# A change to a kernel

A Trainium2 kernel in Tile for eight cores. Each change is traced through the code before it is run; then its result is given, and at the end why.

## The inputs

From the reference program:

~~~python
D_MODEL = 2048
BATCH = 1
SEQ = 256
DEPTH = 2
CHUNK = 64
N_MIXERS = 2
D_FF = 4 * D_MODEL
NORM_EPS = 1e-6
HGRN_EXPAND = 128
HGRN_HEADS = D_MODEL // HGRN_EXPAND
HGRN_DF = HGRN_HEADS * HGRN_EXPAND
HGRN_DV = D_MODEL // HGRN_HEADS
GLA_HEADS = 4
GLA_KEY_DIM = D_MODEL // 2
GLA_VALUE_DIM = D_MODEL
GLA_DK = GLA_KEY_DIM // GLA_HEADS
GLA_DV = GLA_VALUE_DIM // GLA_HEADS
GLA_GATE_RANK = 16
GLA_GATE_NORMALIZER = 16.0
N_HGRN_LAYERS = (DEPTH + 1) // 2
N_GLA_LAYERS = DEPTH // 2
kernel_name = "hybrid_hgrn2_gla_sqrelu_sandwich"
_drawn_inputs = setup_float32
def setup_float32(seed: int = 0) -> dict:
    key = jax.random.key(0)
    ks = jax.random.split(key, 20)
    nrm = lambda k, shape, s: jax.random.normal(k, shape, jnp.float32) * s
    gain = lambda k, shape: 1.0 + 0.02 * jax.random.normal(k, shape, jnp.float32)
    hgrn_in = 3 * HGRN_DF + D_MODEL
    gla_in = 2 * GLA_KEY_DIM + 2 * GLA_VALUE_DIM + GLA_GATE_RANK
    return {
        "x": jax.random.normal(ks[0], (BATCH, SEQ, D_MODEL), jnp.float32),
        "norm_mix_pre": gain(ks[1], (DEPTH, D_MODEL)),
        "norm_mix_post": gain(ks[2], (DEPTH, D_MODEL)),
        "norm_mlp_pre": gain(ks[3], (DEPTH, D_MODEL)),
        "norm_mlp_post": gain(ks[4], (DEPTH, D_MODEL)),
        "hgrn_w_in": nrm(ks[5], (N_HGRN_LAYERS, D_MODEL, hgrn_in), D_MODEL ** -0.5),
        "hgrn_lb_logits": nrm(ks[6], (DEPTH + 1, HGRN_DF), 0.1),
        "hgrn_norm": gain(ks[7], (N_HGRN_LAYERS, HGRN_DV)),
        "hgrn_w_out": nrm(ks[8], (N_HGRN_LAYERS, D_MODEL, D_MODEL), D_MODEL ** -0.5),
        "gla_w_in": nrm(ks[9], (N_GLA_LAYERS, D_MODEL, gla_in), D_MODEL ** -0.5),
        "gla_w_gk": nrm(ks[10], (N_GLA_LAYERS, GLA_GATE_RANK, GLA_KEY_DIM), GLA_GATE_RANK ** -0.5),
        "gla_b_gk": nrm(ks[11], (N_GLA_LAYERS, GLA_KEY_DIM), 0.1),
        "gla_norm": gain(ks[12], (N_GLA_LAYERS, GLA_DV)),
        "gla_w_out": nrm(ks[13], (N_GLA_LAYERS, D_MODEL, D_MODEL), D_MODEL ** -0.5),
        "mlp_w_up": nrm(ks[14], (DEPTH, D_MODEL, D_FF), D_MODEL ** -0.5),
        "mlp_w_down": nrm(ks[15], (DEPTH, D_FF, D_MODEL), D_FF ** -0.5),
    }
def setup_float32(seed=0):
    import zlib
    import numpy as np
    out = dict(_drawn_inputs(seed))
    spreads = {}
    factors = {'norm_mlp_pre': 2.724,
     'norm_mlp_post': 3.076,
     'hgrn_lb_logits': 6.56,
     'gla_norm': 44.984,
     'norm_mix_post': 2.803,
     'hgrn_norm': 2.83,
     'gla_b_gk': 3.546}
    for name, (base, spread) in spreads.items():
        noise = np.random.default_rng([zlib.crc32(name.encode()), seed]).standard_normal(out[name].shape)
        drawn = base * np.exp(spread * noise) if base else spread * noise
        out[name] = __import__('jax').numpy.asarray(drawn.astype(out[name].dtype))
    for name, factor in factors.items():
        out[name] = (out[name] * factor).astype(out[name].dtype)
    return out
def setup_inputs():
    return {k: jnp.asarray(v).astype(jnp.bfloat16) for k, v in setup_float32(0).items()}
~~~

## The kernel

This version passes the check below.

~~~python
import math
import numpy as np
import ml_dtypes
import concourse.bass as bass
import concourse.tile as tile
from concourse.masks import make_identity
from concourse import mybir
ALL = ("core_a", "core_b", "hbm")
F32 = mybir.dt.float32
BF16 = mybir.dt.bfloat16
A = mybir.AluOpType
ACT = mybir.ActivationFunctionType
ET = mybir.EngineType
D = 2048
KT = 16
KP = 17
EPS = 1e-6
GROUPS = [list(range(8))]
LEVELS = [1, 2, 4, 8, 16, 32, 64]
CLIP = -40.0
def input_shard_spec():
    return {
        "hgrn_lb_logits": (None, ALL),
        "hgrn_w_out": (None, ALL, None),
        "gla_w_gk": (None, None, ("core_a", "core_b")),
        "gla_b_gk": (None, ("core_a", "core_b")),
        "gla_norm": (None, "hbm"),
        "gla_w_out": (None, ALL, None),
        "mlp_w_up": (None, None, ALL),
        "mlp_w_down": (None, ALL, None),
    }
def _masks():
    t = np.arange(128)
    m = np.zeros((128, 7, 64), np.float32)
    for li, s in enumerate(LEVELS):
        odd = t[(t // s) % 2 == 1]
        for c, i in enumerate(odd):
            j = t[(t // (2 * s) == i // (2 * s)) & ((t // s) % 2 == 0)]
            m[j, li, c] = 1.0
    return m.reshape(128, 448).astype(ml_dtypes.bfloat16)
class K:
    pass
def kernel(tc, ins, outs):
    nc = tc.nc
    out = outs[0]
    pid_sp = nc.sync.partition_id()
    pid_pool = nc.gpsimd.partition_id()
    nc.scalar.preload_act_table_set("natural_log_exp_and_others")
    import contextlib
    es = contextlib.ExitStack()
    with es:
        P = es.enter_context(tc.sbuf_pool(name="persist", bufs=1))
        W = es.enter_context(tc.tile_pool(name="wts", bufs=1))
        T = es.enter_context(tc.tile_pool(name="tmp", bufs=2))
        PS = es.enter_context(tc.psum_pool(name="psum", bufs=1))
        es.enter_context(tc.manual_schedule(engines={ET.PE, ET.SP}))
        def mm_bank(name="mm"):
            return PS.tile([128, 512], F32, name=name, tag="mm", bufs=4)
        def att_bank(name="att"):
            return PS.tile([128, 512], F32, name=name, tag="att", bufs=3)
        def st_bank(name="st"):
            return PS.tile([128, 512], F32, name=name, tag="st", bufs=1)
        def order(inst, dep):
            info = mybir.DependencyInfo(mybir.DependencyClass.NoSync, mybir.DependencyReason.DATA)
            tc.add_manual_dep(inst.ins, dep.ins.name, info, reason="order")
        zero = P.tile([128, 512], BF16, name="zero")
        nc.vector.memset(zero[:], 0.0)
        def warm(n):
            wb = att_bank("warm")
            for _ in range(n):
                nc.tensor.matmul(wb[:], lhsT=zero[:, 0:128], rhs=zero[:], start=True, stop=True, skip_group_check=True)
        warm(14)
        x = ins["x"]
        xin = []
        def load_x(hf):
            t = W.tile([128, D], BF16, name=f"xin{hf}", tag=f"dn_{hf}")
            nc.sync.dma_start(out=t[:], in_=x[0, hf * 128:(hf + 1) * 128, :])
            xin.append(t)
        load_x(0)
        identb = P.tile([128, 128], BF16, name="identb")
        make_identity(nc, identb[:])
        nw = P.tile([128, 128], BF16, name="nw")
        misc = P.tile([128, 128], BF16, name="misc")
        nc.vector.memset(misc[:], 0.0)
        keys = ("norm_mix_pre", "norm_mix_post", "norm_mlp_pre", "norm_mlp_post")
        def load_norm(eng, n):
            eng.dma_start(out=nw[n * 32:(n + 1) * 32, :], in_=ins[keys[n]][:, :].rearrange("l (k p) -> (l k) p", p=128))
        load_norm(nc.sync, 0)
        nc.gpsimd.dma_start(out=misc[0:6, :], in_=ins["hgrn_lb_logits"][:, :].rearrange("l (h p) -> (l h) p", p=128))
        nc.gpsimd.dma_start(out=misc[6:7, :], in_=ins["hgrn_norm"][:, :])
        nc.gpsimd.dma_start(out=misc[7:9, :], in_=ins["gla_norm"][:, :].rearrange("o (h p) -> (o h) p", p=128))
        nc.gpsimd.dma_start(out=misc[9:11, :], in_=ins["gla_b_gk"][:, :].rearrange("o (h p) -> (o h) p", p=128))
        for n in range(1, 4):
            load_norm(nc.gpsimd, n)
        masks_d = nc.inline_tensor(_masks(), name="lvl_masks")
        masks = P.tile([128, 448], BF16, name="masks")
        nc.gpsimd.dma_start(out=masks[:], in_=masks_d[:])
        wgk = P.tile([128, 256], BF16, name="wgk")
        nc.vector.memset(wgk[:], 0.0)
        nc.gpsimd.dma_start(out=wgk[0:16, :], in_=ins["gla_w_gk"][0, :, :])
        ident = P.tile([128, 128], F32, name="ident")
        nc.gpsimd.tensor_copy(ident[:], identb[:])
        ones = P.tile([128, 128], F32, name="ones")
        nc.vector.memset(ones[:], 1.0)
        onesb = P.tile([128, 128], BF16, name="onesb")
        nc.vector.memset(onesb[:], 1.0)
        epst = P.tile([128, 1], F32, name="epst")
        nc.vector.memset(epst[:], EPS)
        c40 = P.tile([128, 1], F32, name="c40")
        nc.vector.memset(c40[:], -CLIP)
        def col_w(wt, base_cols, npieces, name, slot, ncols=256, off=None, L=None):
            ap = wt[0, :, :].rearrange("(k p) f -> p k f", p=128)
            t = W.tile([128, KT, ncols], BF16, name=name, tag=slot)
            step = KT // npieces
            for i in range(npieces):
                src = ap[:, i * step:(i + 1) * step, off if off is not None else bass.ds(base_cols, ncols)]
                if L is None:
                    nc.sync.dma_start(out=t[:, i * step:(i + 1) * step, :], in_=src)
                else:
                    L.add(t[:, i * step:(i + 1) * step, :], src)
            return t
        def after(insts, dep):
            if dep is None:
                return
            info = mybir.DependencyInfo(mybir.DependencyClass.Sync, mybir.DependencyReason.DATA)
            for i in insts:
                tc.add_manual_dep(i.ins, dep.ins.name, info, reason="dma turn")
        wi = ins["hgrn_w_in"]
        w1 = {}
        for key, base in (("f", 2048), ("q", 0), ("v", 4096), ("g", 6144)):
            w1[key] = col_w(wi, pid_sp * 256 + base, 4 if key == "f" else 2, f"w1{key}", f"in_{key}")
            if key == "f":
                load_x(1)
        class Loads:
            def __init__(self):
                self.q = []
            def add(self, dst, src):
                self.q.append((dst, src))
            def go(self, n, dep=None):
                for dst, src in self.q[:n]:
                    after([nc.sync.dma_start(out=dst, in_=src)], dep)
                self.q = self.q[n:]
        def load_out(L, wt, name):
            t = W.tile([128, 2, D], BF16, name=name, tag="wout")
            L.add(t[:], wt[0, :, :].rearrange("(k p) f -> p k f", p=128))
            return t
        def load_up(L, l):
            tiles = []
            ap = ins["mlp_w_up"][l, :, :].rearrange("(k p) f -> p k f", p=128)
            for j in range(4):
                t = W.tile([128, 4, 1024], BF16, name=f"up{l}_{j}", tag=f"up_{j}")
                for h in range(2):
                    L.add(t[:, 2 * h:2 * h + 2, :], ap[:, j * 4 + 2 * h:j * 4 + 2 * h + 2, :])
                tiles.append(t)
            return tiles
        def load_down(L, l):
            tiles = []
            ap = ins["mlp_w_down"][l, :, :].rearrange("(k p) f -> p k f", p=128)
            for j in range(4):
                t = W.tile([128, 8, 512], BF16, name=f"dn{l}_{j}", tag=f"dn_{j}")
                for h in range(2):
                    L.add(t[:, 4 * h:4 * h + 4, :], ap[:, 4 * h:4 * h + 4, j * 512:(j + 1) * 512])
                tiles.append(t)
            return tiles
        WN = P.tile([128, 128], F32, name="WN")
        MS = P.tile([128, 16], F32, name="MS")
        Hs = [P.tile([128, KT, 16], F32, name=f"H{hf}") for hf in range(2)]
        def wn(n, l):
            return WN[:, n * 32 + l * 16:n * 32 + (l + 1) * 16]
        ptm = PS.tile([128, 1024], BF16, name="ptm", tag="st", bufs=1)
        nc.tensor.transpose(ptm[:, 0:32], nw[0:32, :], identb[0:32, 0:32])
        WA = P.tile([128, 32], F32, name="WA")
        with tc.high_priority():
            wa_copy = nc.vector.tensor_copy(WA[:], ptm[:, 0:32])
        def late_consts():
            pt = PS.tile([128, 1024], BF16, name="ptc", tag="st", bufs=1)
            nc.tensor.transpose(pt[:, 128:256], misc[:], identb[:])
            nc.vector.tensor_copy(MS[:], pt[:, 128:144])
            lg = MS[:, 0:6].rearrange("p (l h) -> p h l", h=2)
            nc.vector.tensor_reduce(mx[:], lg, axis=mybir.AxisListType.X, op=A.max)
            nc.vector.tensor_tensor(le[:], lg, mx[:].unsqueeze(2).broadcast_to([128, 2, 3]), op=A.subtract)
            nc.scalar.activation(le[:], le[:], ACT.Exp)
            nc.vector.tensor_reduce(lsum[:], le[:], axis=mybir.AxisListType.X, op=A.add)
            nc.vector.reciprocal(lsum[:], lsum[:])
            nc.vector.tensor_tensor(lb[:], le[:, :, 0], lsum[:], op=A.mult)
            nc.vector.tensor_scalar(oml[:], lb[:], -1.0, 1.0, op0=A.mult, op1=A.add)
        def late_weights():
            pt = PS.tile([128, 1024], BF16, name="ptw", tag="st", bufs=1)
            nc.tensor.transpose(pt[:, 0:128], nw[:], identb[:])
            nc.vector.tensor_copy(WN[:], pt[:, 0:128])
            for l in range(2):
                nc.gpsimd.tensor_tensor(WW[:, l * 16:(l + 1) * 16], wn(1, l), wn(2, l), op=A.mult)
        WW = P.tile([128, 32], F32, name="WW")
        lb = P.tile([128, 2], F32, name="lb")
        oml = P.tile([128, 2], F32, name="oml")
        mx = P.tile([128, 2], F32, name="mx")
        le = P.tile([128, 2, 3], F32, name="le")
        lsum = P.tile([128, 2], F32, name="lsum")
        def power(o, i, scale, p):
            l = T.tile([128, 256], F32, name="rsl", tag="rsl")
            n = 1
            for d in i.shape[1:]:
                n *= d
            lv = l[:, 0:n]
            if len(i.shape) == 3:
                lv = lv.rearrange("p (a b) -> p a b", b=i.shape[2])
            nc.scalar.activation(lv, i, ACT.Ln, bias=epst[:], scale=scale)
            return nc.scalar.activation(o, lv, ACT.Exp, scale=p)
        def rsqrt(o, i, scale):
            return power(o, i, scale, -0.5)
        hn0 = []
        def x_norm(hf):
            xt = xin[hf]
            ss = T.tile([128, 2], F32, name=f"xss{hf}")
            jk = W.tile([128, 2048], F32, name=f"xjunk{hf}", tag=["dn_2", "up_2"][hf])
            junk, junk2 = jk[:, 0:1024], jk[:, 1024:2048]
            i1 = nc.scalar.activation(junk, xt[:, 0:1024], ACT.Square, accum_out=ss[:, 0:1])
            if hf == 0:
                nc.vector.scalar_tensor_tensor(junk2, xt[:, 1024:2048], 1.0, xt[:, 1024:2048], op0=A.mult, op1=A.mult, accum_out=ss[:, 1:2])
            else:
                i2 = nc.scalar.activation(junk2, xt[:, 1024:2048], ACT.Square, accum_out=ss[:, 1:2])
                order(i1, ini.ea)
                order(i2, ini.ea)
            s1 = T.tile([128, 1], F32, name=f"xs1{hf}")
            i3 = nc.vector.tensor_tensor(s1[:], ss[:, 0:1], ss[:, 1:2], op=A.add)
            if hf == 1:
                order(i3, ini.ev)
            rs = T.tile([128, 1], F32, name=f"xrs{hf}")
            rsqrt(rs[:], s1[:], 1.0 / D)
            dg = T.tile([128, 128], BF16, name="xdiag", tag="xdiag")
            nc.vector.tensor_scalar(dg[:], identb[:], rs[:], None, op0=A.mult)
            return dg
        def x_flip(hf, dg):
            hn = P.tile([128, KP, 128], BF16, name=f"hn0_{hf}")
            for g in range(4):
                pb = mm_bank("ptx")
                for k in range(4):
                    kt = g * 4 + k
                    nc.tensor.matmul(pb[:, k * 128:(k + 1) * 128], lhsT=xin[hf][:, kt * 128:(kt + 1) * 128], rhs=dg[:], start=True, stop=True, skip_group_check=True)
                if g != 1:
                    ini.ev = nc.vector.tensor_tensor(hn[:, g * 4:g * 4 + 4, :], pb[:].rearrange("p (k t) -> p k t", t=128), WA[:, g * 4:g * 4 + 4].unsqueeze(2).broadcast_to([128, 4, 128]), op=A.mult)
                else:
                    for k in range(4):
                        kt = g * 4 + k
                        ini.ea = nc.scalar.activation(hn[:, kt, :], pb[:, k * 128:(k + 1) * 128], ACT.Copy, scale=WA[:, kt:kt + 1])
            hn0.append(hn)
        ini = K()
        xs0 = x_norm(0)
        x_flip(0, xs0)
        warm(3)
        sel = P.tile([128, 16], BF16, name="sel")
        nc.gpsimd.tensor_copy(sel[:], identb[:, bass.ds(pid_pool * 16, 16)])
        def own_rows():
            pxo = st_bank("pxo")
            for hf in range(2):
                for kt in range(KT):
                    c = hf * 256 + kt * 16
                    nc.tensor.matmul(pxo[:, c:c + 16], lhsT=xin[hf][:, kt * 128:(kt + 1) * 128], rhs=sel[:], start=True, stop=True, skip_group_check=True)
            for hf in range(2):
                nc.scalar.activation(Hs[hf][:], pxo[:, hf * 256:(hf + 1) * 256].rearrange("p (k t) -> p k t", t=16), ACT.Copy)
        HN = [P.tile([128, 8, KP, 16], BF16, name=f"HN{hf}") for hf in range(2)]
        RECV = [P.tile([128, 8, KP, 16], BF16, name=f"RECV{hf}") for hf in range(2)]
        def all_to_all(hf, send, n=KT):
            dst, src = RECV[hf][:, :, 0:n, :], send[:, :, 0:n, :]
            with tc.collective(replica_groups=GROUPS, shared_outs=[RECV[hf][:]], sems=1, stream=f"a2a{hf}") as cc:
                inc = cc.remote_dma_broadcast_einops(
                    dst.rearrange("p r k t -> p r (k t)"), src.rearrange("p r k t -> p r (k t)"),
                    remote_sem=cc.sems[0], rearrange="R p S f -> S p R f")
                cc.wait_inc(cc.sems[0], inc, acquire=[RECV[hf][:]])
        def all_gather(hf, mine, n=KT):
            with tc.collective(replica_groups=GROUPS, shared_outs=[HN[hf][:]], sems=1, stream=f"ag{hf}") as cc:
                inc = cc.remote_dma_broadcast_einops(
                    HN[hf][:, :, 0:n, :].rearrange("p r k t -> p r (k t)"), mine[:, 0:n, :].rearrange("p k t -> p (k t)"),
                    remote_sem=cc.sems[0], repeat="R p f -> S p R f")
                cc.wait_inc(cc.sems[0], inc, acquire=[HN[hf][:]])
        def proj_T(wt, rhs, c0, ncols, name, pb=None, p0=0):
            pb = pb or mm_bank(name)
            nm = ncols // 128
            for m in range(nm):
                for k in range(KT):
                    nc.tensor.matmul(pb[:, p0 + m * 128:p0 + (m + 1) * 128], lhsT=wt[:, k, c0 + m * 128:c0 + (m + 1) * 128], rhs=rhs(k),
                                     start=(k == 0), stop=(k == KT - 1), skip_group_check=True)
            return pb
        def proj_tok(wt, rhs, ncols, name, pb=None, c0=0):
            pb = pb or mm_bank(name)
            for k in range(KT):
                nc.tensor.matmul(pb[:, c0:c0 + ncols], lhsT=rhs(k), rhs=wt[:, k, 0:ncols], start=(k == 0), stop=(k == KT - 1), skip_group_check=True)
            return pb
        KQL = [P.tile([128, 7, 2, 128], BF16, name=f"KQL{hf}") for hf in range(2)]
        def sig_from(x):
            r = T.tile([128, 256], F32, name="xc", tag="xc", bufs=3)
            nc.scalar.activation(r[:], x, ACT.Relu, bias=c40[:])
            e = T.tile([128, 256], F32, name="se", tag="se")
            nc.scalar.activation(e[:], r[:], ACT.Exp, scale=-1.0, bias=c40[:])
            nc.scalar.activation(e[:], e[:], ACT.Ln, bias=1.0)
            s = T.tile([128, 256], F32, name="sg", tag="sg", bufs=2)
            nc.scalar.activation(s[:], e[:], ACT.Exp, scale=-1.0)
            return r, s
        def blk(ap, s, which):
            return ap.rearrange("p h (n e s) -> p h n e s", e=2, s=s)[:, :, :, which, :]
        def new_kq(a):
            a.KQ = T.tile([128, 2, 2, 128], F32, name="kq", tag="kq")
            a.SP = T.tile([128, 2, 2, 128], F32, name="sp", tag="sp")
            nc.gpsimd.memset(a.SP[:, :, 0, :], 1.0)
        def pat(ap, off, dims):
            return bass.AP(ap.tensor, ap.offset + off, [list(ap.ap[0])] + dims)
        def decay_levels(hf, at):
            kq, sp = at.KQ[:], at.SP[:]
            at.KL = KQL[hf]
            at.KQb = T.tile([128, 2, 2, 128], BF16, name="kqb", tag="kqb")
            nc.scalar.activation(at.KQb[:], kq, ACT.Copy)
            first = None
            for li, s in enumerate(LEVELS):
                nb = 64 // s
                for h in range(2):
                    two = [[128 + s, 2], [2 * s, nb], [1, s]]
                    i = nc.vector.tensor_tensor(pat(at.KL[:, li], 128 * h, [[s, 2], [2 * s, nb], [1, s]]), pat(kq, 256 * h, two), pat(sp, 256 * h, two), op=A.mult)
                    if first is None:
                        first = i
                for h in range(2):
                    two = [[128 + s, 2], [2 * s, nb], [1, s]]
                    tot = [[-s, 2], [2 * s, nb], [0, s]]
                    nc.vector.tensor_tensor(pat(sp, 256 * h, two), pat(sp, 256 * h, two), pat(sp, 256 * h + 128 + 2 * s - 1, tot), op=A.mult)
            at.X = T.tile([128, 2, 128], BF16, name="xlev", tag=f"xlev{hf}", bufs=1)
            at.xi = nc.vector.tensor_tensor(at.X[:], at.KQ[:, :, hf, :], at.SP[:, :, hf, :], op=A.mult)
            return first
        def scores(hf, at, prev, nu):
            at.MG, at.MD, at.MX = [], [], []
            gd = att_bank("gd")
            for u in range(nu):
                g = att_bank("g")
                dts = [u] if nu == 2 else [0, 1]
                for li in range(7):
                    for n, d in enumerate(dts):
                        s = LEVELS[li]
                        kl = at.KL[:, li, d, :] if li else at.KQb[:, d, 0, :]
                        nc.tensor.matmul(g[:, li * 64:(li + 1) * 64], lhsT=kl, rhs=at.KL[:, li, d, :].rearrange("p (n e s) -> p n e s", e=2, s=s)[:, :, 1, :],
                                         start=(n == 0), stop=(n == len(dts) - 1), skip_group_check=True)
                for n, d in enumerate(dts):
                    nc.tensor.matmul(gd[:, u * 128:(u + 1) * 128], lhsT=at.KQb[:, d, 0, :], rhs=at.KQb[:, d, 1, :],
                                     start=(n == 0), stop=(n == len(dts) - 1), skip_group_check=True)
                if hf == 1:
                    for n, d in enumerate(dts):
                        nc.tensor.matmul(gd[:, 256 + u * 128:256 + (u + 1) * 128], lhsT=prev.X[:, d, :], rhs=at.X[:, d, :],
                                         start=(n == 0), stop=(n == len(dts) - 1), skip_group_check=True)
                mg = T.tile([128, 448], BF16, name="mg", tag="mg")
                nc.vector.tensor_tensor(mg[:], g[:, 0:448], masks[:], op=A.mult)
                at.MG.append(mg)
            md = T.tile([128, nu, 128], BF16, name="md", tag="md")
            nc.vector.tensor_tensor(md[:], gd[:, 0:nu * 128].rearrange("p (u t) -> p u t", u=nu),
                                    ident[:].unsqueeze(1).broadcast_to([128, nu, 128]), op=A.mult)
            at.MD = md
            if hf == 1:
                mxx = T.tile([128, nu, 128], BF16, name="mxx", tag="mxx")
                nc.scalar.activation(mxx[:], gd[:, 256:256 + nu * 128].rearrange("p (u t) -> p u t", u=nu), ACT.Copy)
                at.MX = mxx
        def attn_out(hf, at, prev, nu):
            ob = mm_bank("oT")
            for e in range(2):
                u = e if nu == 2 else 0
                o = ob[:, e * 128:(e + 1) * 128]
                vs = at.v[:, e * 128:(e + 1) * 128]
                nc.tensor.matmul(o, lhsT=vs, rhs=at.MD[:, u, :], start=True, stop=False, skip_group_check=True)
                for li, s in enumerate(LEVELS):
                    oo = o.rearrange("p (n e s) -> p n e s", e=2, s=s)[:, :, 1, :]
                    last = hf == 0 and li == 6
                    nc.tensor.matmul(oo, lhsT=vs, rhs=at.MG[u][:, li * 64:(li + 1) * 64].rearrange("p (n s) -> p n s", s=s), start=False, stop=last, skip_group_check=True)
                if hf == 1:
                    nc.tensor.matmul(o, lhsT=prev.v[:, e * 128:(e + 1) * 128], rhs=at.MX[:, u, :], start=False, stop=True, skip_group_check=True)
            return ob
        def evac_v(pb, scale=1.0):
            v = T.tile([128, 256], BF16, name="v", tag="v", bufs=2)
            nc.scalar.activation(v[:], pb[:, 0:256], ACT.Copy, scale=scale)
            return v
        def gate(pb, rsb=None):
            x = pb[:, 0:256]
            if rsb is not None:
                xg = T.tile([128, 2, 128], F32, name="xg", tag="xg")
                nc.vector.tensor_tensor(xg[:], x.rearrange("p (e t) -> p e t", t=128), rsb.unsqueeze(1).broadcast_to([128, 2, 128]), op=A.mult)
                x = xg[:].rearrange("p e t -> p (e t)")
            r, s = sig_from(x)
            gs = T.tile([128, 2, 128], F32, name="gs", tag="gs")
            nc.vector.scalar_tensor_tensor(gs[:].rearrange("p e t -> p (e t)"), r[:], -CLIP, s[:], op0=A.subtract, op1=A.mult)
            return gs
        def send_tile(hf):
            return T.tile([128, 8, KP, 16], BF16, name="send", tag=f"send{hf}", bufs=1)
        def evac_send(send, pb, b, act=False):
            dst = send[:, :, b * 4:b * 4 + 4, :].rearrange("p s m t -> p m s t")
            src = pb[:].rearrange("p (m s t) -> p m s t", m=4, t=16)
            if b % 2 == 0 and not act:
                return nc.vector.tensor_copy(dst, src)
            return nc.scalar.activation(dst, src, ACT.Copy)
        def out_proj(send, wt, on, act=False):
            for b in range(4):
                pb = mm_bank("po")
                for m in range(4):
                    for k in range(2):
                        mt = b * 4 + m
                        nc.tensor.matmul(pb[:, m * 128:(m + 1) * 128], lhsT=wt[:, k, mt * 128:(mt + 1) * 128], rhs=on[:, k, :],
                                         start=(k == 0), stop=(k == 1), skip_group_check=True)
                last = evac_send(send, pb, b, act)
            return last
        def col_sums(m):
            sq = T.tile([128, KT, 16], F32, name="sq", tag="sq", bufs=1)
            nc.scalar.activation(sq[:], m, ACT.Square)
            part = T.tile([128, 16], F32, name="part", tag="part")
            nc.vector.tensor_reduce(part[:], sq[:].rearrange("p k t -> p t k"), axis=mybir.AxisListType.X, op=A.add)
            return part
        def all_sums(part):
            sb = st_bank("sb")
            nc.tensor.matmul(sb[:, 0:16], lhsT=ones[:], rhs=part[:], start=True, stop=True)
            return sb[:, 0:16]
        def bt(ap):
            return ap.unsqueeze(1).broadcast_to([128, KT, 16])
        def bk(ap):
            return ap.unsqueeze(2).broadcast_to([128, KT, 16])
        def mtile(hf):
            return T.tile([128, KT, 16], F32, name="m", tag=f"m{hf}", bufs=1)
        def wtile(hf, nm):
            return T.tile([128, KT, 16], F32, name=nm, tag="wk", bufs=3)
        def t16(nm):
            return T.tile([128, 16], F32, name=nm, tag=f"t16{nm}")
        def reduce_dve(hf):
            m = mtile(hf)
            nc.vector.tensor_reduce(m[:], RECV[hf][:, :, 0:KT, :].rearrange("p r k t -> p k t r"), axis=mybir.AxisListType.X, op=A.add)
            return m[:]
        def reduce_pe(hf):
            pm = mm_bank("pm")
            for r in range(8):
                nc.tensor.matmul(pm[:, 0:256], lhsT=identb[:], rhs=RECV[hf][:, r, 0:KT, :].rearrange("p k t -> p (k t)"),
                                 start=(r == 0), stop=(r == 7), skip_group_check=True)
            return pm[:, 0:256].rearrange("p (k t) -> p k t", t=16)
        def reduce_gla(hf):
            ps = [att_bank("pa"), att_bank("pa")]
            sb = st_bank("sh")
            nc.tensor.matmul(sb[:, 0:128], lhsT=onesb[:], rhs=RECV[hf][:, :, KT, :], start=True, stop=True)
            for h in range(4):
                for r in range(2):
                    nc.tensor.matmul(ps[h // 2][:, (h % 2) * 256:(h % 2 + 1) * 256], lhsT=identb[:],
                                     rhs=RECV[hf][:, 2 * h + r, 0:KT, :].rearrange("p k t -> p (k t)"),
                                     start=(r == 0), stop=(r == 1), skip_group_check=True)
            hs = T.tile([128, 4, 16], F32, name="hs", tag="hs")
            nc.vector.tensor_reduce(hs[:], sb[:, 0:128].rearrange("p (h r t) -> p h t r", r=2, t=16), axis=mybir.AxisListType.X, op=A.add)
            rsh = T.tile([128, 4, 16], F32, name="rsh", tag="rsh")
            rsqrt(rsh[:], hs[:], 1.0 / 512)
            mh = T.tile([128, 4, KT, 16], BF16, name="mh", tag="mh", bufs=1)
            for i in range(2):
                nc.vector.tensor_tensor(mh[:, 2 * i:2 * i + 2, :, :], ps[i][:].rearrange("p (h k t) -> p h k t", h=2, t=16),
                                        rsh[:, 2 * i:2 * i + 2, :].unsqueeze(2).broadcast_to([128, 2, KT, 16]), op=A.mult)
            yield
            pm = mm_bank("pm")
            for h in range(4):
                nc.tensor.matmul(pm[:, 0:256], lhsT=identb[:], rhs=mh[:, h].rearrange("p k t -> p (k t)"), start=(h == 0), stop=(h == 3), skip_group_check=True)
            return pm[:, 0:256].rearrange("p (k t) -> p k t", t=16)
        rs2 = [None, None]
        hwi = [None, None]
        def chain_mix(hf, l, red):
            if red is reduce_gla:
                g = reduce_gla(hf)
                with tc.high_priority():
                    next(g)
                yield
            with tc.high_priority():
                if red is reduce_gla:
                    try:
                        next(g)
                    except StopIteration as e:
                        m = e.value
                else:
                    m = red(hf)
                hwa = wtile(hf, "hwa")
                nc.gpsimd.tensor_tensor(hwa[:], Hs[hf][:], bk(wn(2, l)), op=A.mult)
                part = col_sums(m)
                mww = wtile(hf, "mww")
                nc.vector.tensor_tensor(mww[:], m, bk(WW[:, l * 16:(l + 1) * 16]), op=A.mult)
            yield
            with tc.high_priority():
                sb = all_sums(part)
                rs = t16("rs")
                rsqrt(rs[:], sb, 1.0 / D)
                nc.vector.tensor_tensor(mww[:], mww[:], bt(rs[:]), op=A.mult)
                hw = T.tile([128, KP, 16], BF16, name="hw", tag=f"hw{hf}", bufs=1)
                hwi[hf] = nc.vector.tensor_tensor(hw[:, 0:KT, :], mww[:], hwa[:], op=A.add)
                all_gather(hf, hw)
            mw = wtile(hf, "mw")
            order(nc.vector.tensor_tensor(mw[:], m, bk(wn(1, l)), op=A.mult), hwi[hf])
            nc.vector.tensor_tensor(mw[:], mw[:], bt(rs[:]), op=A.mult)
            nc.vector.tensor_tensor(Hs[hf][:], Hs[hf][:], mw[:], op=A.add)
            part = col_sums(Hs[hf][:])
            yield
            sb = all_sums(part)
            lv = t16("lv")
            nc.scalar.activation(lv[:], sb, ACT.Ln, bias=epst[:], scale=1.0 / D)
            c1, c2 = T.tile([128, 16], F32, name="c1", tag=f"c1{hf}", bufs=1), T.tile([128, 16], F32, name="c2", tag=f"c2{hf}", bufs=1)
            nc.scalar.activation(c1[:], lv[:], ACT.Exp, scale=-1.0)
            nc.scalar.activation(c2[:], lv[:], ACT.Exp, scale=-2.0)
            rs2[hf] = (c1, c2)
            yield
        def chain_mlp(hf, l, red, tail):
            c1, c2 = rs2[hf]
            with tc.high_priority():
                m = red(hf)
                part = col_sums(m)
                mw = wtile(hf, "mw")
                nc.vector.tensor_tensor(mw[:], m, bk(wn(3, l)), op=A.mult)
                mc = wtile(hf, "mc")
                nc.gpsimd.tensor_tensor(mc[:], mw[:], bt(c1[:]), op=A.mult)
            yield
            with tc.high_priority():
                sb = all_sums(part)
                var = t16("var")
                nc.vector.tensor_tensor(var[:], sb, c2[:], op=A.mult)
                rs = t16("rs")
                rsqrt(rs[:], var[:], 1.0 / D)
                nc.vector.tensor_tensor(mc[:], mc[:], bt(rs[:]), op=A.mult)
                t = tail(hf, mc)
            if t is not None:
                yield from t
            yield
        def tail_mix(hf, mc):
            nc.vector.tensor_tensor(Hs[hf][:], Hs[hf][:], mc[:], op=A.add)
            hw = T.tile([128, KP, 16], BF16, name="hw", tag=f"hw{hf}", bufs=1)
            nc.vector.tensor_tensor(hw[:, 0:KT, :], Hs[hf][:], bk(wn(0, 1)), op=A.mult)
            sq = T.tile([128, KT, 16], F32, name="sq", tag="sq", bufs=1)
            nc.scalar.activation(sq[:], Hs[hf][:], ACT.Square)
            with nc.allow_low_precision("partial sums"):
                hwi[hf] = nc.vector.tensor_reduce(hw[:, KT, :], sq[:].rearrange("p k t -> p t k"), axis=mybir.AxisListType.X, op=A.add)
            all_gather(hf, hw, KP)
        def mlp_up(hf, up, hooks={}):
            u = T.tile([128, 8, 128], BF16, name="u", tag=f"u{hf}", bufs=1)
            for b in range(2):
                pb = mm_bank("pu")
                for m in range(4):
                    mt = b * 4 + m
                    for k in range(KT):
                        nc.tensor.matmul(pb[:, m * 128:(m + 1) * 128], lhsT=up[k // 4][:, k % 4, mt * 128:(mt + 1) * 128], rhs=HN[hf][:, :, k, :],
                                         start=(k == 0), stop=(k == KT - 1), skip_group_check=True)
                    if mt in hooks:
                        next(hooks[mt])
                for c in range(2):
                    cs = slice(c * 256, (c + 1) * 256)
                    uo = u[:, b * 4 + 2 * c:b * 4 + 2 * c + 2, :].rearrange("p m t -> p (m t)")
                    r = T.tile([128, 256], F32, name="r", tag=f"r{c}", bufs=1)
                    if c == 0:
                        nc.scalar.activation(r[:], pb[:, cs], ACT.Relu)
                        nc.scalar.activation(uo, r[:], ACT.Square)
                    else:
                        with tc.high_priority():
                            nc.vector.tensor_scalar(r[:], pb[:, cs], 0.0, None, op0=A.max)
                            nc.vector.tensor_tensor(uo, r[:], r[:], op=A.mult)
            return u
        def mlp_down(hf, dn, u, hooks={}):
            send = send_tile(hf)
            for b in range(4):
                pb = mm_bank("pd")
                for m, k in ([(m, k) for k in range(8) for m in range(4)] if b == 0 else [(m, k) for m in range(4) for k in range(8)]):
                    nc.tensor.matmul(pb[:, m * 128:(m + 1) * 128], lhsT=dn[b][:, k, m * 128:(m + 1) * 128], rhs=u[:, k, :],
                                     start=(k == 0 and (b > 0 or m == 0)), stop=(k == 7), skip_group_check=True)
                last = evac_send(send, pb, b, True)
                if b in hooks:
                    next(hooks[b])
            all_to_all(hf, send)
            return last
        def rhs0(hf):
            return lambda k: hn0[hf][:, k, :]
        def rhsn(hf):
            return lambda k: HN[hf][:, :, k, :]
        HC = hn0
        def rhsc(hf):
            return lambda k: HC[hf][:, k, :]
        at = [K(), K()]
        hg_gain = [MS[:, 6:7], MS[:, 6:7]]
        def proj2(wt, hf, name):
            pb = mm_bank(name)
            ks = [0, 1, 2, 3, 8, 9, 10, 11, 12, 13, 14, 15, 4, 5, 6, 7]
            for k in ks:
                for m in range(2):
                    nc.tensor.matmul(pb[:, m * 128:(m + 1) * 128], lhsT=wt[:, k, m * 128:(m + 1) * 128], rhs=rhs0(hf)(k),
                                     start=(k == 0 and m == 0), stop=(k == ks[-1]), skip_group_check=True)
            return pb
        def hg_f(hf, pf=None):
            new_kq(at[hf])
            pf = pf or proj2(w1["f"], hf, "pf")
            _, s = sig_from(pf[:, 0:256])
            f, k = at[hf].SP[:, :, 1, :], at[hf].KQ[:, :, 0, :]
            for h in range(2):
                nc.vector.tensor_scalar(f[:, h, :], s[:, h * 128:(h + 1) * 128], oml[:, h:h + 1], lb[:, h:h + 1], op0=A.mult, op1=A.add)
            nc.vector.tensor_scalar(k, f, -1.0, 1.0, op0=A.mult, op1=A.add)
        def hg_q(hf):
            r, s = sig_from(proj2(w1["q"], hf, "pq")[:, 0:256])
            nc.vector.scalar_tensor_tensor(at[hf].KQ[:, :, 1, :], r[:].rearrange("p (h t) -> p h t", t=128), -CLIP, s[:].rearrange("p (h t) -> p h t", t=128), op0=A.subtract, op1=A.mult)
            first = decay_levels(hf, at[hf])
            if hf == 1:
                order(first, at[0].xi)
        def hg_v(hf):
            at[hf].v = evac_v(proj_tok(w1["v"], rhs0(hf), 256, "pv"))
        def hg_g(hf, pg=None):
            pg = pg or proj_T(w1["g"], rhs0(hf), 0, 128, "pg")
            at[hf].gs = gate(proj_T(w1["g"], rhs0(hf), 128, 128, "pg", pg, 128))
        def hg_out_a(hf):
            a = at[hf]
            a.ob = attn_out(hf, a, at[0], 2)
            a.osq = T.tile([128, 256], BF16, name="osq", tag="osq")
            nc.scalar.activation(a.osq[:], a.ob[:, 0:256], ACT.Square)
            a.t = T.tile([128, 256], F32, name="ot", tag="ot", bufs=1)
            nc.vector.scalar_tensor_tensor(a.t[:], a.ob[:, 0:256], MS[:, 6:7], a.gs[:].rearrange("p h t -> p (h t)"), op0=A.mult, op1=A.mult)
        def hg_out_b(hf):
            a = at[hf]
            sb = mm_bank("osum")
            nc.tensor.matmul(sb[:, 0:256], lhsT=onesb[:], rhs=a.osq[:], start=True, stop=True)
            rs = T.tile([128, 256], F32, name="ors", tag="ors", bufs=1)
            rsqrt(rs[:], sb[:, 0:256], 1.0 / 128)
            a.on = T.tile([128, 2, 128], BF16, name="on", tag="on")
            nc.vector.tensor_tensor(a.on[:].rearrange("p h t -> p (h t)"), a.t[:], rs[:], op=A.mult)
        def hg_out_c(hf):
            send = send_tile(hf)
            last = out_proj(send, wout1, at[hf].on, hf == 0)
            all_to_all(hf, send)
            return last
        with tc.high_priority():
            pf = proj2(w1["f"], 0, "pf")
            late_consts()
            hg_f(0, pf)
        x_flip(1, x_norm(1))
        L0 = Loads()
        wout1 = load_out(L0, ins["hgrn_w_out"], "wout1")
        up1 = load_up(L0, 0)
        L0.go(7)
        dn1 = load_down(L0, 0)
        with tc.high_priority():
            hg_q(0)
        hg_f(1)
        late_weights()
        own_rows()
        hg_q(1)
        with tc.high_priority():
            hg_v(0); hg_g(0)
            scores(0, at[0], at[0], 2)
        hg_v(1)
        with tc.high_priority():
            hg_out_a(0)
        pg = proj_T(w1["g"], rhs0(1), 0, 128, "pg")
        with tc.high_priority():
            hg_out_b(0)
        hg_g(1, pg)
        with tc.high_priority():
            last = hg_out_c(0)
        L0.go(3, last)
        cA = chain_mix(0, 0, reduce_pe)
        scores(1, at[1], at[0], 2)
        warm(2)
        next(cA)
        hg_out_a(1)
        next(cA)
        hg_out_b(1)
        warm(2)
        L0.go(3, hg_out_c(1))
        cB = chain_mix(1, 0, reduce_dve)
        wg = ins["gla_w_in"]
        w2 = {}
        L1 = Loads()
        w2["r"] = col_w(wg, None, 1, "w2r", "in_r", ncols=16, off=slice(6144, 6160), L=L1)
        for key, base, mul, slot in (("k", 1024, None, "in_f"), ("q", 0, None, "in_q"), ("v", 2048, 256, "in_v"), ("g", 4096, 256, "in_g")):
            off = (pid_sp // 2) * 256 + base if mul is None else pid_sp * 256 + base
            w2[key] = col_w(wg, off, 2, f"w2{key}", slot, L=L1)
        w2r = w2["r"]
        wout2 = load_out(L1, ins["gla_w_out"], "wout2")
        u = [None, None]
        u[0] = mlp_up(0, up1, {0: cA, 1: cB, 5: cB})
        L0.go(4, hwi[1])
        L1.go(3, hwi[1])
        L1.go(4, mlp_down(0, dn1, u[0], {1: cB}))
        cA = chain_mlp(0, 0, reduce_dve, tail_mix)
        u[1] = mlp_up(1, up1, {0: cA, 5: cA})
        L1.go(3, hwi[0])
        L2 = Loads()
        up2 = load_up(L2, 1)
        gl_gain = [MS[:, 7:8], MS[:, 8:9]]
        at = [K(), K()]
        def gl_k(hf, hook=None):
            a = at[hf]
            new_kq(a)
            sb = st_bank("sx")
            nc.tensor.matmul(sb[:, 0:128], lhsT=onesb[:], rhs=HN[hf][:, :, KT, :], start=True, stop=True, skip_group_check=True)
            a.rsx = T.tile([128, 129], F32, name="rsx", tag="rsx")
            a.rsb, a.rsc = a.rsx[:, 0:128], a.rsx[:, 128:129]
            rsqrt(a.rsb, sb[:, 0:128], 1.0 / D)
            pr = att_bank("pr")
            for k in range(KT):
                nc.tensor.matmul(pr[0:16, 0:128], lhsT=w2r[:, k, :], rhs=HN[hf][:, :, k, :], start=(k == 0), stop=(k == KT - 1), skip_group_check=True)
            rT = T.tile([16, 128], BF16, name="rT", tag="rT")
            nc.vector.tensor_tensor(rT[:], pr[0:16, 0:128], a.rsb[0:16, :], op=A.mult)
            pk = proj_T(w2["k"], rhsn(hf), 0, 256, "pk")
            if hook is not None:
                next(hook)
            pg = att_bank("pgk")
            for d in range(2):
                nc.tensor.matmul(pg[:, d * 128:(d + 1) * 128], lhsT=wgk[0:16, d * 128:(d + 1) * 128], rhs=rT[:], start=True, stop=True, skip_group_check=True)
            xg = T.tile([128, 2, 128], F32, name="xg", tag="xg")
            ab = T.tile([128, 2, 128], F32, name="ab", tag="se")
            for d in range(2):
                nc.scalar.activation(ab[:, d, :], pg[:, d * 128:(d + 1) * 128], ACT.Abs, bias=MS[:, 9 + d:10 + d])
                nc.vector.tensor_scalar(xg[:, d, :], pg[:, d * 128:(d + 1) * 128], MS[:, 9 + d:10 + d], 0.0, op0=A.add, op1=A.min)
            nc.scalar.activation(ab[:], ab[:], ACT.Exp, scale=-1.0)
            nc.scalar.activation(ab[:], ab[:], ACT.Ln, bias=1.0)
            nc.vector.tensor_tensor(xg[:], xg[:], ab[:], op=A.subtract)
            a.fi = nc.scalar.activation(a.SP[:, :, 1, :], xg[:], ACT.Exp, scale=1.0 / 16)
            nc.vector.tensor_tensor(a.KQ[:, :, 0, :], pk[:, 0:256].rearrange("p (h t) -> p h t", t=128), a.rsb.unsqueeze(1).broadcast_to([128, 2, 128]), op=A.mult)
        def gl_q(hf):
            a = at[hf]
            pq = proj_T(w2["q"], rhsn(hf), 0, 256, "pq")
            nc.vector.scalar_tensor_tensor(a.KQ[:, :, 1, :], pq[:, 0:256].rearrange("p (h t) -> p h t", t=128), 1.0 / 16, a.rsb.unsqueeze(1).broadcast_to([128, 2, 128]), op0=A.mult, op1=A.mult)
            decay_levels(hf, a)
        def gl_h(hf):
            for k0, k1 in ((16, 17), (0, 4), (4, 8), (8, 12), (12, 16)):
                nc.scalar.activation(HC[hf][:, k0:k1, :].rearrange("p k (r t) -> p k r t", t=16), HN[hf][:, :, k0:k1, :].rearrange("p r k t -> p k r t"), ACT.Copy)
        def gl_c(hf):
            a = at[hf]
            sb = st_bank("sy")
            nc.tensor.matmul(sb[:, 128:129], lhsT=HC[hf][:, KT, :], rhs=onesb[:, 0:1], start=True, stop=True, skip_group_check=True)
            rsqrt(a.rsc, sb[:, 128:129], 1.0 / D)
        def gl_v(hf):
            at[hf].v = evac_v(proj_tok(w2["v"], rhsc(hf), 256, "pv"), at[hf].rsc)
        def gl_g(hf, pg=None):
            pg = pg or proj_T(w2["g"], rhsn(hf), 0, 128, "pg")
            at[hf].gs = gate(proj_T(w2["g"], rhsn(hf), 128, 128, "pg", pg, 128), at[hf].rsb)
        def gl_attn(hf):
            a = at[hf]
            a.send = send_tile(hf)
            ob = attn_out(hf, a, at[0], 1)
            a.on = T.tile([128, 2, 128], BF16, name="on", tag="on")
            for e in range(2):
                nc.vector.scalar_tensor_tensor(a.on[:, e, :], ob[:, e * 128:(e + 1) * 128], MS[:, 7 + e:8 + e], a.gs[:, e, :], op0=A.mult, op1=A.mult)
            osq = T.tile([128, 256], F32, name="osq", tag="ot", bufs=1)
            nc.scalar.activation(osq[:], ob[:, 0:256], ACT.Square)
            nc.gpsimd.tensor_tensor(a.send[:, :, KT, :], osq[:, 0:128].rearrange("p (s t) -> p s t", t=16),
                                    osq[:, 128:256].rearrange("p (s t) -> p s t", t=16), op=A.add)
        def gl_out(hf):
            last = out_proj(at[hf].send, wout2, at[hf].on)
            all_to_all(hf, at[hf].send, KP)
            return last
        def early():
            gl_k(0); gl_q(0); gl_h(0)
            yield
        L2.go(4)
        L2.go(4, mlp_down(1, dn1, u[1], {1: early()}))
        dn2 = load_down(L2, 1)
        cB = chain_mlp(1, 0, reduce_pe, tail_mix)
        gl_c(0)
        gl_v(0)
        pg = proj_T(w2["g"], rhsn(0), 0, 128, "pg")
        next(cB)
        gl_g(0, pg)
        next(cB)
        with tc.high_priority():
            scores(0, at[0], at[0], 1)
        with tc.high_priority():
            gl_attn(0)
        warm(6)
        with tc.high_priority():
            last = gl_out(0)
        L2.go(4, last)
        cA = chain_mix(0, 1, reduce_gla)
        gl_k(1, cA)
        gl_q(1)
        next(cA)
        pg = proj_T(w2["g"], rhsn(1), 0, 128, "pg")
        next(cA)
        L2.go(4, hwi[0])
        gl_h(1)
        gl_g(1, pg)
        gl_c(1); gl_v(1)
        cB = chain_mix(1, 1, reduce_gla)
        def late():
            scores(1, at[1], at[0], 1)
            yield
            gl_attn(1)
            yield
            gl_out(1)
            yield
        lt = late()
        u[0] = mlp_up(0, up2, {0: lt, 2: lt, 3: lt, 4: cA, 7: cB})
        mlp_down(0, dn2, u[0], {0: cB, 1: cB})
        ov = out[0, :, :].flatten().rearrange("(x q p) -> q x p", q=128, p=256)
        def tail_out(hf, mc):
            hT = T.tile([128, 2, 16, 8], BF16, name="hT", tag="hT", bufs=1)
            with tc.high_priority():
                nc.vector.tensor_tensor(hT[:].rearrange("p g t j -> p t j g"), Hs[hf][:].rearrange("p (j g) t -> p t j g", g=2), mc[:].rearrange("p (j g) t -> p t j g", g=2), op=A.add)
            yield
            pf = PS.tile([128, 256], BF16, name="pfin", tag="att", bufs=3)
            for g in range(2):
                nc.tensor.transpose(pf[:, g * 128:(g + 1) * 128], hT[:, g].rearrange("p t j -> p (t j)"), identb[:])
            fin = T.tile([128, 2, 128], BF16, name="fin", tag="fin", bufs=1)
            nc.vector.tensor_copy(fin[:].rearrange("p g q -> p (g q)"), pf[:])
            with tc.collective(replica_groups=GROUPS, shared_outs=[OUTB[hf][:]], sems=1, stream=f"fin{hf}") as cc:
                inc = cc.remote_dma_broadcast_einops(OUTB[hf][:], fin[:].rearrange("p g q -> p (g q)"), remote_sem=cc.sems[0], repeat="R p f -> S p R f")
                cc.wait_inc(cc.sems[0], inc, acquire=[OUTB[hf][:]])
            nc.sync.dma_start(out=ov[:, hf * 8:(hf + 1) * 8, :], in_=OUTB[hf][:])
        OUTB = [W.tile([128, 8, 256], BF16, name=f"outb{hf}", tag=f"in_{'fq'[hf]}") for hf in range(2)]
        cA = chain_mlp(0, 1, reduce_dve, tail_out)
        u[1] = mlp_up(1, up2, {0: cB, 1: cA, 5: cA, 7: cA})
        mlp_down(1, dn2, u[1])
        warm(10)
        cB = chain_mlp(1, 1, reduce_pe, tail_out)
        next(cB); next(cB); next(cB)
~~~

## The check

Each version is built for the chip and then run in the instruction-level simulator with its race detector on. The run must end, and the outputs must be finite and agree with the reference within bounds. A version can fail by a data race, a semaphore race, a deadlock, NaN or inf, wrong values, a read of memory that it has not written, or a refusal by the build. The simulator fills memory that was never written with NaN and refuses most reads of bytes that still belong to an earlier tile. Tile gives a tile its slot at its first write; tiles of one tag take their slots in the order in which the code first writes them, while other ready work may be reordered; a deadlock over slots is found when the kernel is built.

## Change 1, to the kernel above

~~~diff
--- before.py
+++ after.py
@@ -129,7 +129,7 @@
         w1 = {}
         for key, base in (("f", 2048), ("q", 0), ("v", 4096), ("g", 6144)):
             w1[key] = col_w(wi, pid_sp * 256 + base, 4 if key == "f" else 2, f"w1{key}", f"in_{key}")
-            if key == "f":
+            if key == "q":
                 load_x(1)
         class Loads:
             def __init__(self):
@@ -148,9 +148,9 @@
             tiles = []
             ap = ins["mlp_w_up"][l, :, :].rearrange("(k p) f -> p k f", p=128)
             for j in range(4):
-                t = W.tile([128, 4, 1024], BF16, name=f"up{l}_{j}", tag=f"up_{j}")
+                t = W.tile([128, KT, 256], BF16, name=f"up{l}_{j}", tag=f"up_{j}")
                 for h in range(2):
-                    L.add(t[:, 2 * h:2 * h + 2, :], ap[:, j * 4 + 2 * h:j * 4 + 2 * h + 2, :])
+                    L.add(t[:, 8 * h:8 * h + 8, :], ap[:, 8 * h:8 * h + 8, j * 256:(j + 1) * 256])
                 tiles.append(t)
             return tiles
         def load_down(L, l):
@@ -214,17 +214,13 @@
             ss = T.tile([128, 2], F32, name=f"xss{hf}")
             jk = W.tile([128, 2048], F32, name=f"xjunk{hf}", tag=["dn_2", "up_2"][hf])
             junk, junk2 = jk[:, 0:1024], jk[:, 1024:2048]
-            i1 = nc.scalar.activation(junk, xt[:, 0:1024], ACT.Square, accum_out=ss[:, 0:1])
             if hf == 0:
-                nc.vector.scalar_tensor_tensor(junk2, xt[:, 1024:2048], 1.0, xt[:, 1024:2048], op0=A.mult, op1=A.mult, accum_out=ss[:, 1:2])
+                nc.scalar.activation(junk, xt[:, 0:1024], ACT.Square, accum_out=ss[:, 0:1])
             else:
-                i2 = nc.scalar.activation(junk2, xt[:, 1024:2048], ACT.Square, accum_out=ss[:, 1:2])
-                order(i1, ini.ea)
-                order(i2, ini.ea)
+                nc.vector.scalar_tensor_tensor(junk, xt[:, 0:1024], 1.0, xt[:, 0:1024], op0=A.mult, op1=A.mult, accum_out=ss[:, 0:1])
+            nc.vector.scalar_tensor_tensor(junk2, xt[:, 1024:2048], 1.0, xt[:, 1024:2048], op0=A.mult, op1=A.mult, accum_out=ss[:, 1:2])
             s1 = T.tile([128, 1], F32, name=f"xs1{hf}")
-            i3 = nc.vector.tensor_tensor(s1[:], ss[:, 0:1], ss[:, 1:2], op=A.add)
-            if hf == 1:
-                order(i3, ini.ev)
+            nc.vector.tensor_tensor(s1[:], ss[:, 0:1], ss[:, 1:2], op=A.add)
             rs = T.tile([128, 1], F32, name=f"xrs{hf}")
             rsqrt(rs[:], s1[:], 1.0 / D)
             dg = T.tile([128, 128], BF16, name="xdiag", tag="xdiag")
@@ -238,13 +234,12 @@
                     kt = g * 4 + k
                     nc.tensor.matmul(pb[:, k * 128:(k + 1) * 128], lhsT=xin[hf][:, kt * 128:(kt + 1) * 128], rhs=dg[:], start=True, stop=True, skip_group_check=True)
                 if g != 1:
-                    ini.ev = nc.vector.tensor_tensor(hn[:, g * 4:g * 4 + 4, :], pb[:].rearrange("p (k t) -> p k t", t=128), WA[:, g * 4:g * 4 + 4].unsqueeze(2).broadcast_to([128, 4, 128]), op=A.mult)
+                    nc.vector.tensor_tensor(hn[:, g * 4:g * 4 + 4, :], pb[:].rearrange("p (k t) -> p k t", t=128), WA[:, g * 4:g * 4 + 4].unsqueeze(2).broadcast_to([128, 4, 128]), op=A.mult)
                 else:
                     for k in range(4):
                         kt = g * 4 + k
-                        ini.ea = nc.scalar.activation(hn[:, kt, :], pb[:, k * 128:(k + 1) * 128], ACT.Copy, scale=WA[:, kt:kt + 1])
+                        nc.scalar.activation(hn[:, kt, :], pb[:, k * 128:(k + 1) * 128], ACT.Copy, scale=WA[:, kt:kt + 1])
             hn0.append(hn)
-        ini = K()
         xs0 = x_norm(0)
         x_flip(0, xs0)
         warm(3)
@@ -533,7 +528,7 @@
                 for m in range(4):
                     mt = b * 4 + m
                     for k in range(KT):
-                        nc.tensor.matmul(pb[:, m * 128:(m + 1) * 128], lhsT=up[k // 4][:, k % 4, mt * 128:(mt + 1) * 128], rhs=HN[hf][:, :, k, :],
+                        nc.tensor.matmul(pb[:, m * 128:(m + 1) * 128], lhsT=up[mt // 2][:, k, (mt % 2) * 128:(mt % 2 + 1) * 128], rhs=HN[hf][:, :, k, :],
                                          start=(k == 0), stop=(k == KT - 1), skip_group_check=True)
                     if mt in hooks:
                         next(hooks[mt])
@@ -621,21 +616,22 @@
             pf = proj2(w1["f"], 0, "pf")
             late_consts()
             hg_f(0, pf)
-        x_flip(1, x_norm(1))
         L0 = Loads()
         wout1 = load_out(L0, ins["hgrn_w_out"], "wout1")
         up1 = load_up(L0, 0)
-        L0.go(7)
+        L0.go(6)
         dn1 = load_down(L0, 0)
         with tc.high_priority():
             hg_q(0)
+        warm(5)
+        hg_v(0)
+        x_flip(1, x_norm(1))
         hg_f(1)
+        hg_q(1)
         late_weights()
-        own_rows()
-        hg_q(1)
-        with tc.high_priority():
-            hg_v(0); hg_g(0)
+        with tc.high_priority():
             scores(0, at[0], at[0], 2)
+            hg_g(0)
         hg_v(1)
         with tc.high_priority():
             hg_out_a(0)
@@ -643,15 +639,17 @@
         with tc.high_priority():
             hg_out_b(0)
         hg_g(1, pg)
+        own_rows()
         with tc.high_priority():
             last = hg_out_c(0)
-        L0.go(3, last)
+        L0.go(2, last)
         cA = chain_mix(0, 0, reduce_pe)
         scores(1, at[1], at[0], 2)
         warm(2)
         next(cA)
         hg_out_a(1)
         next(cA)
+        L0.go(1, hwi[0])
         hg_out_b(1)
         warm(2)
         L0.go(3, hg_out_c(1))
@@ -667,7 +665,7 @@
         wout2 = load_out(L1, ins["gla_w_out"], "wout2")
         u = [None, None]
         u[0] = mlp_up(0, up1, {0: cA, 1: cB, 5: cB})
-        L0.go(4, hwi[1])
+        L0.go(5, hwi[1])
         L1.go(3, hwi[1])
         L1.go(4, mlp_down(0, dn1, u[0], {1: cB}))
         cA = chain_mlp(0, 0, reduce_dve, tail_mix)
~~~

### Trace

**Step 1. The hunks in order.**
- `load_x(1)` is issued after the `w1q` loads, not after `w1f` (tag `dn_1`, SP queue).
- `load_up` tiles go from `[128, 4, 1024]` to `[128, KT, 256]`, tags `up_0..up_3`; each piece takes 8 k-tiles and 256 columns.
- `x_norm`: half 1's squares move to VectorE, and three `order` edges go.
- `x_flip`: `ini.ev` and `ini.ea` go, with `ini = K()`.
- `mlp_up`: `lhsT` becomes `up[mt // 2][:, k, (mt % 2) * 128:...]`.
- Main sequence: `x_flip(1, x_norm(1))` moves below `L0`, `L0.go(6)`, `hg_q(0)`, a new `warm(5)` and `hg_v(0)`; `hg_q(1)` moves ahead of `late_weights`; `hg_g(0)` moves behind `scores(0)`.
- `own_rows()` moves to just before `hg_out_c(0)`; `L0.go(3, last)` becomes `L0.go(2, last)`.
- New `L0.go(1, hwi[0])`.
- `L0.go(4, hwi[1])` becomes `L0.go(5, hwi[1])`.

**Step 2. `load_x(1)`.** Does any reader come before the load in code? `xin[1]` is first indexed in `x_norm(1)` and `own_rows`, both far below the loop over `w1`. `xin.append(t)` still runs second, so index 1 is half 1. The move only delays the data. Closed.

**Step 3. The up layout.** Old bytes per partition: 4·1024·2 = 8192. New: 16·256·2 = 8192. `mlp_w_up` is sharded on its last axis, so `ap` is `[128, 16, 1024]`. For j = 0, h = 0 the source is k 0..7, columns 0..255; for j = 3, h = 1 it is k 8..15, columns 768..1023. The destination `t[:, 8h:8h+8, :]` is `[128, 8, 256]`, the same shape. In `mlp_up`, mt = 0 reads tile 0 columns 0..127, mt = 3 reads tile 1 columns 128..255, and mt = 7 reads tile 3 columns 128..255, which is global column 896 = 7·128. Both layers use the same `load_up`. The values agree.

**Step 4. `x_norm(1)` on VectorE.** `scalar_tensor_tensor` reads bf16 `xt` twice from one SBUF tile, so both inputs start in the same quadrant, and writes F32 `junk` and `ss[:, 0:1]`. The second instruction writes `junk2` and `ss[:, 1:2]`, so the columns are disjoint. The sum then reads both, and Tile places the semaphores for that tile dependency. No remaining line names `ini`: its uses were the three `order` calls and the two assignments, all removed. This arithmetic is sound, provided `jk` can get its slot.

**Step 5. Piece counts of `L0`.** The queue holds 1 (`wout1`) + 8 (`up1`) + 8 (`dn1`) = 17. The new calls issue 6 + 2 + 1 + 3 + 5 = 17, so nothing is left unloaded. `L0.go(1, hwi[0])` follows the second `next(cA)`, which is the segment of `chain_mix` that assigns `hwi[hf] = nc.vector.tensor_tensor(...)`; the dependency object exists.

By name, `go(6)` issues `wout1`, `up1_0` h0 and h1, `up1_1` h0 and h1, and `up1_2` h0. `go(2, last)` issues `up1_2` h1 and `up1_3` h0. The first call therefore performs the first write of `up1_2`, tag `up_2`.

**Step 6. Who else uses tag `up_2`?** In `x_norm`: `jk = W.tile([128, 2048], F32, name=f"xjunk{hf}", tag=["dn_2", "up_2"][hf])`. For hf = 1 that is `up_2`. Pool `W` has `bufs=1`, and neither call passes its own `bufs`, so `up1_2` and `xjunk1` share exactly one slot of 8192 bytes (2048·4 = 8192).

In the version before, `x_flip(1, x_norm(1))` stood above `L0 = Loads()`, so `xjunk1` was written first, then released, and `up1_2` followed. After the change the code order is: `L0.go(6)` starts the `up1_2` h0 DMA, and only later `x_norm(1)` writes `junk`. By the rule in the check section, the tile the code writes first takes the slot first, so `up1_2` owns it and `xjunk1` has to wait until `up1_2` is released.

**Step 7. Can `up1_2` be released before `xjunk1` is needed?** A tile is released once all its accessors are done. The accessors of `up1_2` are its two loads and the matmuls in `mlp_up(0, up1, ...)` and `mlp_up(1, up1, ...)` at mt = 4 and 5 (`up[mt // 2]` = `up[2]`). Those matmuls are on PE, and the kernel holds `tc.manual_schedule(engines={ET.PE, ET.SP})`, so PE instructions keep code order.

The chain runs as follows.
- The `xjunk1` write waits for the release of `up1_2`.
- `ss`, `s1`, `rs` and `dg` of half 1 come from the two instructions that write `junk` and `junk2`, since `accum_out` belongs to the same instruction.
- `x_flip(1, ...)` has PE matmuls with `rhs=dg[:]`, which wait for `dg`.
- All later PE work, `mlp_up` included, sits behind those matmuls in code order.
- `up1_2` is released only after `mlp_up` matmuls.

That is a cycle. The remaining load adds another arm: `up1_2` h1 is in `go(2, last)`, where `last` is the final `evac_send` of `hg_out_c(0)`, whose PE inputs also stand behind `x_flip(1)`.

**Step 8. Could scheduling freedom open the cycle?** `x_norm(1)`'s VectorE writes need only `xin[1]`, so they might be ready early. But the two tiles share a tag, and first writes in one tag follow code order; both the `W.tile` calls and the writes put `up1_2` ahead. Priority does not cross that: `x_norm(1)` is not even under `tc.high_priority()`. The `go(6)` DMA carries no `dep`, and SP is manually scheduled, so it stands first. The cycle holds for every schedule.

**Step 9. Remaining moves, briefly.** `own_rows` now reads `xin` later. `dn1_0` first reuses tag `dn_0` in `L0.go(3, hg_out_c(1))`, which comes after `own_rows` in code, as does `dn1_1` h0 on `dn_1`; those two have the opposite, safe order. `Hs` is written before `chain_mix` reads it. `hg_q(1)` before `late_weights` touches no `WN`. `hg_v(0)` reads `hn0[0]`, filled by `x_flip(0)`. `order(first, at[0].xi)` still has `xi` set by `hg_q(0)`. `warm(5)` takes one `att` bank and has no reader. No second failure stands out here.

**Step 10. Weighing.** The layout change and the counts are consistent. The one certain fault is the shared `up_2` slot: `up1_2` takes it at `L0.go(6)`, `xjunk1` waits for its release, and the releasing matmuls wait behind `x_flip(1)`. Since a deadlock over slots is found when the kernel is built, the forecast is a deadlock at build, before any value is computed.

Verdict before the run: it deadlocks (chance of passing: 3 in 100).

### Result

The version deadlocked.

~~~text
concourse.bass_interp.DeadlockException: Deadlock detected!
Tile sp_2007 (needed by I-2008, InstMemset from kernel.py::299) is waiting for a slot of tag 'sp' (without tag= or offset=, a tile's tag is its name) of pool 'tmp' (bufs=2); all of that tag's slots are held by sp_1576, sp_455.
Tile xjunk1_415 (needed by I-416, InstTensorScalarPtr from kernel.py::220) is waiting for a slot of tag 'up_2' of pool 'wts' (bufs=1); all of that tag's slots are held by up0_2_304.
If the tiles on a line above must be live at the same time, raise bufs= for their tag or give some of them another tag.
Core 0, ins I-419, InstTensorTensor from kernel.py::223 deadlocked waiting for instruction I-416, InstTensorScalarPtr from kernel.py::220 to complete in instruction I-419
Core 0, ins I-419, InstTensorTensor from kernel.py::223 deadlocked waiting for instruction I-417, InstTensorScalarPtr from kernel.py::221 to complete in instruction I-419
Core 0, ins I-422, InstActivation from kernel.py::207 deadlocked waiting for instruction I-419, InstTensorTensor from kernel.py::223 to complete in instruction I-422
Core 0, ins I-423, InstActivation from kernel.py::208 deadlocked waiting for instruction I-422, InstActivation from kernel.py::207 to complete in instruction I-423
Core 0, ins I-425, InstTensorScalarPtr from kernel.py::227 deadlocked waiting for instruction I-423, InstActivation from kernel.py::208 to complete in instruction I-425
Core 0, ins I-428, InstMatmult from kernel.py::235 deadlocked waiting for instruction I-425, InstTensorScalarPtr from kernel.py::227 to complete in instruction I-428
Core 0, ins I-429, InstMatmult from kernel.py::235 deadlocked waiting for instruction I-425, InstTensorScalarPtr from kernel.py::227 to complete in instruction I-429
Core 0, ins I-429, InstMatmult from kernel.py::235 deadlocked waiting for instruction I-428, InstMatmult from kernel.py::235 to start in instruction I-429
Core 0, ins I-430, InstMatmult from kernel.py::235 deadl
~~~

## Trying a fix

Steps 6 and 7 found this: `xjunk1_415`, needed by I-416, lacks the only `up_2` slot, held by `up0_2_304`. The `sp` line likely follows from the stall. The junk tile needs an equal-sized slot written later: `up_3`, untouched until `L0.go(2, last)`, while the load order stays.

~~~diff
--- before.py
+++ after.py
@@ -213,5 +213,5 @@
             xt = xin[hf]
             ss = T.tile([128, 2], F32, name=f"xss{hf}")
-            jk = W.tile([128, 2048], F32, name=f"xjunk{hf}", tag=["dn_2", "up_2"][hf])
+            jk = W.tile([128, 2048], F32, name=f"xjunk{hf}", tag=["dn_2", "up_3"][hf])
             junk, junk2 = jk[:, 0:1024], jk[:, 1024:2048]
             if hf == 0:
~~~

Both tiles take 8192 bytes per partition, so no space is added. `L0.go(6)` ends inside `up_2`; `xjunk1` writes `up_3` first and is released after two VectorE squares, which need only `xin[1]` and reach no later PE work. The `up_3` load comes afterwards. The remaining risk is a second fault among the moved calls, such as `own_rows` or `hg_g(0)`; their tag orders and the 17 pieces appear consistent, so a pass is expected. Chance of passing: 88 in 100.

The patched version passed the check.

The pass confirms that `up_3` removes the wait between the tiles and that the moved calls hide no second failure in the check; the patched version was not run on a chip. The patch cures the fault and keeps the whole change. It puts no new wait on the `up_3` load in effect: that load already waits for `last`, whose matmuls stand behind `x_flip(1)`, and so behind the squares that use `xjunk1`. Tag `dn_2`, first loaded in `L0.go(5, hwi[1])`, would also do by the code.

## Why change 1 failed

The rule that decides the case comes from the check's text: tiles of one tag are first written in the order in which the code writes them, so the tile that is written first takes a single slot first; by step 7 it keeps that slot until all its accessors are done, and here the last of them stand behind `x_flip(1)` on PE.

Before change 1, `x_flip(1, x_norm(1))` stood above `L0.go(7)`. The scratch `jk` of half 1 therefore used `up_2` and gave it back before any weight load on that tag.

On a chip. The build stops while the instructions are being ordered, so no program exists and nothing reaches a chip.

The trace in hindsight. The forecast of a deadlock was right. Steps 6 and 7 decided it.

Step 5 errs in "By name, `go(6)` issues `wout1`, `up1_0` h0 and h1": `load_up(L0, 0)` has l = 0, so `f"up{l}_{j}"` gives `up0_0`, and the holder is `up0_2`. The names `up1_j` belong to `load_up(L2, 1)`; the same slip runs through steps 6 to 8 and step 10, and in step 9 `dn1_0` and `dn1_1` are `dn0_0` and `dn0_1`. The cause is untouched. The counts hold: 6 + 2 + 1 + 3 + 5 = 17.

The result agrees with step 8: the scheduler found no order that opens the cycle, though one build does not by itself prove this for every schedule. The failing run produced no outputs, so the values argued in steps 3, 4 and 9 were first checked by the run of the patched version. It passed with the new layout and the moved calls in place, as a whole and not hunk by hunk.

To carry over. When a block with scratch in a borrowed single-slot tag moves past a load call, list the pieces that call issues and check whether one takes that tag first, with its release behind the moved block on an in-order engine.
